# A change to a kernel

A Trainium2 kernel in raw Bass. Each change is traced through the code before it is run; then its result is given, and at the end why.

## The inputs

From the reference program:

~~~python
D_MODEL = 1024
BATCH = 1
SEQ = 512
DEPTH = 1
DEC_BATCH = 8
DEC_SEQ = 1
PAST_LEN = 4096
PAGE_SIZE = 128
N_META = 16
D_MIX = 2 * D_MODEL
SSD_WIDTH = D_MODEL // 1
SSD_HEAD_DIM = 64
SSD_HEADS = SSD_WIDTH // SSD_HEAD_DIM
SSD_GROUPS = 2
SSD_HPG = SSD_HEADS // SSD_GROUPS
SSD_STATE = 128
SSD_CONV = 4
SSD_CHUNK = 128
SSD_CONV_DIM = SSD_WIDTH + 2 * SSD_GROUPS * SSD_STATE
S5_WIDTH = D_MIX - SSD_WIDTH
S5_GROUP_CH = 16
S5_GROUPS = S5_WIDTH // S5_GROUP_CH
S5_STATE = 64
IN_COLS = SSD_WIDTH + SSD_CONV_DIM + SSD_HEADS + S5_WIDTH
MOE_GROUPS = 4
MOE_EPG = 8
MOE_EXPERTS = MOE_GROUPS * MOE_EPG
MOE_TOP_K = 2
MOE_D_FF = 512
EPS = 1e-6
kernel_name = 'hymba_ssd_s5_hiermoe_step'
~~~

The reference program's inputs, by name, type and shape:

~~~text
x_prompt: float32 [1, 512, 1024]
x_sample: float32 [8, 1, 1024]
state_ssd_conv: float32 [1, 8, 3, 1536]
state_ssd_ssm: float32 [1, 8, 16, 64, 128]
state_s5_re: float32 [1, 8, 64, 64]
state_s5_im: float32 [1, 8, 64, 64]
meta_tokens: float32 [16, 1024]
norm_mix: float32 [1, 1024]
w_in: float32 [1, 1024, 3600]
conv_w: float32 [1, 4, 1536]
conv_b: float32 [1, 1536]
dt_bias: float32 [1, 16]
a_log: float32 [1, 16]
d_ssd: float32 [1, 16]
ssd_norm: float32 [1, 1024]
s5_a_re: float32 [1, 64, 64]
s5_a_im: float32 [1, 64, 64]
s5_log_dt: float32 [1, 64]
s5_b_re: float32 [1, 64, 64, 16]
s5_b_im: float32 [1, 64, 64, 16]
s5_c_re: float32 [1, 64, 16, 64]
s5_c_im: float32 [1, 64, 16, 64]
s5_d: float32 [1, 64, 16]
w_glu: float32 [1, 1024, 1024]
b_glu: float32 [1, 1024]
s5_norm: float32 [1, 1024]
w_out: float32 [1, 2048, 1024]
norm_ffn: float32 [1, 1024]
router_coarse_w: float32 [1, 1024, 4]
router_coarse_b: float32 [1, 4]
router_fine_w: float32 [1, 4, 1024, 8]
router_fine_b: float32 [1, 4, 8]
w_gate: float32 [1, 32, 1024, 512]
w_up: float32 [1, 32, 1024, 512]
w_down: float32 [1, 32, 512, 1024]
norm_final: float32 [1024]
~~~

## The kernel

This version passes the check below. Parts that the changes do not touch are left out, as marked.

~~~python
from contextlib import ExitStack
import numpy as np
import concourse.bass as bass
from concourse import mybir
F32 = mybir.dt.float32
F32R = mybir.dt.float32r
BF16 = mybir.dt.bfloat16
I32 = mybir.dt.int32
ACT = mybir.ActivationFunctionType
ALU = mybir.AluOpType
AX = mybir.AxisListType
P = 128
D = 1024
KD = D // P
SEQ = 512
META = 16
NP_ = META + SEQ
NS = 8
N = NP_ + NS
SPLIT = 264
HALVES = ((0, SPLIT), (SPLIT, N))
TT = [(i * P, min(P, N - i * P)) for i in range(5)]
NT = N - META
HALF = NT // 2
HALVES_T = ((META, META + HALF), (META + HALF, N))
TR = [(i * P, min(P, NT - i * P)) for i in range(5)]
REST = TR[4][1]
CH = [(i * P, min(P, NP_ - i * P)) for i in range(5)]
EPS = 1e-6
HEADS, HD, NSTATE, CONV = 16, 64, 128, 4
XBC = 12
G5, C5, S5 = 64, 16, 64
J = 8
NC5 = NP_ // J
COL_S0 = NC5 + 1
COL_S7 = COL_S0 + NS
UC = COL_S7 + NS
WIN = 96
YC = COL_S7
E, EPG, EG, FF = 32, 8, 4, 512
T = 64
MAXT = E + (2 * NT) // (T + 1)
IDXC = 56
TURN = 19
RING = 2
LAST = (4, 0, 1, 2, 3)
WBUF = 3
BCW = 516
E_LOOP = E // WBUF
PF_GMIX, PF_CW, PF_CB, PF_D, PF_GSSD, PF_GS5, PF_BGLU, PF_ALOG, PF_N = 0, 8, 56, 68, 76, 84, 92, 100, 108
C_ID, C_TRI, C_SGN, C_M0, C_M1, C_VAL, C_TOK, C_IO, C_N = 0, 128, 256, 257, 258, 259, 264, 269, 333
MAGIC = 12582912.0
ABSENT = 4096.0
TWO_PI_HI, TWO_PI_MID = 6.28125, 0.0019340515136718750
TWO_PI_LO = 2 * np.pi - TWO_PI_HI - TWO_PI_MID
PI_F = 3.1415925
def build(nc, a):
    ctx = ExitStack()
    with ctx:
        def sb(name, shape, dt=F32):
            return ctx.enter_context(nc.sbuf_tensor("sb_" + name, shape, dt))
        def sem(name):
            return ctx.enter_context(nc.semaphore(name))
        def scratch(name, shape, dt=F32):
            return nc.dram_tensor(name, shape, dt, kind="Internal").ap()
        u_scr = scratch("u_scr", [D, N])
        y_scr = scratch("y_scr", [D, N])
        bc_scr = scratch("bc_scr", [NS, BCW])
        x_scr = scratch("x_scr", [NT, D])
        sum_scr = scratch("sum_scr", [NT, D])
        arena_at = -(-nc.sbuf_base // 32) * 32
        arena = sb("arena", [P, 47408])
        def rounded(name, off, *shape):
            return nc.alloc_sbuf_tensor_at("sb_" + name, [P, *shape], F32R, offset=arena_at + 4 * off)
        def part(off, *shape, p=(0, P)):
            n = int(np.prod(shape))
            v = arena[p[0]:p[1], off:off + n]
            if len(shape) == 1:
                return v
            names = "abcd"[:len(shape)]
            return v.rearrange(f"p ({' '.join(names)}) -> p {' '.join(names)}",
                               **{k: s for k, s in zip(names, shape)})
# ... lines 83 to 90 left out
        U = part(14944, 5328)
# ... lines 92 to 96 left out
        VT = [part(o, 32, J, C5) for o in (29488, 34352)]
# ... lines 98 to 107 left out
        def tv(i):
            return part(tmp + G5 * i, G5)
# ... lines 110 to 130 left out
        sig = part(30832, KD, N)
        sq4, sqsum = part(8208, 4, NT), [part(44016 + NT * i, NT) for i in range(2)]
        root_b = sqsum
        wo = [part(14944, KD, 512), part(4096, KD, 512)]
# ... lines 135 to 142 left out
        Wd_to = [part(o + 8192, 2, 2 * D) for o in W_off]
        xg = [part(4288 + 1024 * i, D, p=(0, T)) for i in range(RING)]
        xst = part(8384, D, p=(0, T))
        xt = part(9408, KD, T)
        ht = part(9920, 2, P)
        Lt = part(4288, NT, p=(0, 36))
        xs = [part(o, D) for o in (4824, 5848, 6872, 19040, 20064)]
        first = part(21088, D, p=(0, T))
        g8 = part(10344, KD)
        rt = [8208]
        def small(*shape):
            rt[0] += int(np.prod(shape))
            return part(rt[0] - int(np.prod(shape)), *shape)
# ... lines 156 to 165 left out
        G = [part(10352 + 2048 * i, 2, D) for i in range(5)]
# ... lines 167 to 175 left out
        x1 = [part(1024 * i, D) for i in range(4)] + [kxf[:, 0:D]]
        x1T = [part(19040 + NT * d, NT) for d in range(6)] + [kxf[:, D + NT * u:D + NT * u + NT] for u in range(2)]
        sqx = kxf[:, D + 2 * NT:D + 3 * NT]
        iomv = kxf[:, 2 * D + 608:2 * D + 608 + 5 * E].rearrange("p (i e) -> p i e", e=E)
        oh_row = kxf[:, D:D + 10 * T].rearrange("p (a t) -> p a t", t=T)
        oh_tile, oh_tok = (kxf[:, D + 10 * T + 10 * IDXC * i:D + 10 * T + 10 * IDXC * (i + 1)].rearrange(
            "p (a t) -> p a t", t=IDXC) for i in range(2))
        yo = [kxf[0:T, D + 1024 * u:D + 1024 * u + 1024] for u in range(2)]
        s5b = sb("s5b", [P, 14 * G5])
        Aj = s5b[:, 0:4 * G5].rearrange("p (o a g) -> p o a g", o=2, a=2)
        sst = s5b[:, 4 * G5:12 * G5].rearrange("p (b g) -> p b g", b=NS)
        rec = s5b[:, 12 * G5:14 * G5].rearrange("p (a g) -> p a g", a=2)
        sqx_sum = s5b[:, 0:NT]
        sg, hh = (sst.rearrange("p b g -> p (b g)")[:, 256 * i:256 * i + 256] for i in range(2))
        ncp = sb("ncp", [P, XBC, CONV - 1])
# ... lines 191 to 201 left out
        ssum = sb("ssum", [P, 5])
        tok_of = sb("tok_of", [T, IDXC], I32)
        gate_of = sb("gate_of", [P, IDXC])
        idc = [sb(f"idc{i}", [T, 1], I32)[:] for i in range(RING)]
        rwc = [sb(f"rwc{i}", [T, 1], I32)[:] for i in range(2)]
        cum = sb("cum", [1, E + 1], I32)
        gate = sb("gate", [P, 2, 5])
        onb = sb("onb", [P, 2, P], BF16)
        ps = ctx.enter_context(nc.psum_tensor("ps", [P, 8, 512], F32))
        ident = cst[:, C_ID:C_ID + P]
        tri = cst[:, C_TRI:C_TRI + P]
        def bc(ap, axis, n):
            v = ap.unsqueeze(axis)
            return v.broadcast_to([*v.shape[:axis], n, *v.shape[axis + 1:]])
        ld_x = [sem(f"ld_x{i}") for i in range(2)]
        ld_const, ld_s5, ld_stk, ld_misc = sem("ld_const"), sem("ld_s5"), sem("ld_stk"), sem("ld_misc")
# ... lines 218 to 242 left out
        y_mm, y_ev, st_mm, st_ev, ssm_out = (sem(x) for x in (
            "y_mm", "y_ev", "st_mm", "st_ev", "ssm_out"))
        ds_mm, ds_ev, ea_out, bcs_mm, bcs_ev = (sem(x) for x in ("ds_mm", "ds_ev", "ea_out", "bcs_mm", "bcs_ev"))
        h0s_ld = [sem(f"h0s_ld{i}") for i in range(2)]
        h0s_st = [sem(f"h0s_st{i}") for i in range(2)]
        bc_st, bc_ld = sem("bc_st"), sem("bc_ld")
        hn_done, hdec_done = sem("hn_done"), sem("hdec_done")
        zs_done, gt_done, ys_done = sem("zs_done"), sem("gt_done"), sem("ys_done")
        yraw_ld, smv_done = [sem(f"yraw_ld{i}") for i in range(2)], sem("smv_done")
        gelu_done, y2_done = sem("gelu_done"), sem("y2_done")
        wo_ld = [sem(f"wo_ld{i}") for i in range(2)]
        wo_hid, wo_lod, yh_done = sem("wo_hid"), sem("wo_lod"), sem("yh_done")
        x1_ld, o_mm, o_ev = sem("x1_ld"), sem("o_mm"), sem("o_ev")
        moe_ld, xs_sq, xs_done, xs_st, xroot_done, x1t_mm, x1t_ev, lg_mm, sq_free = (
            sem(x) for x in ("moe_ld", "xs_sq", "xs_done", "xs_st", "xroot_done", "x1t_mm",
                             "x1t_ev", "lg_mm", "sq_free"))
        r_in, r_out, hot_done, rank_mm, slot_done, oh_done, tab_mm, tab_ev = (sem(x) for x in (
            "r_in", "r_out", "hot_done", "rank_mm", "slot_done", "oh_done", "tab_mm", "tab_ev"))
        wg_ld = [sem(f"wg_ld{i}") for i in range(WBUF)]
        wu_ld = [sem(f"wu_ld{i}") for i in range(WBUF)]
        wd_ld = [sem(f"wd_ld{i}") for i in range(WBUF)]
        gath = [sem(f"gath{i}") for i in range(RING)]
        idc_done, staged, xtr, xev, gmm, umm, silu, hr, htr, hev, dmm, yev = (sem(x) for x in (
            "idc_done", "staged", "xtr", "xev", "gmm", "umm", "silu", "hr", "htr", "hev", "dmm", "yev"))
        rwc_done, yst, yo_free = sem("rwc_done"), sem("yst"), sem("yo_free")
        sum_st = sem("sum_st")
        gy = [sem(f"gy{i}") for i in range(5)]
        fo_done, wr_done = sem("fo_done"), sem("wr_done")
        gsrc = a["w_gate"].rearrange("e (p k) n -> e p k n", k=KD)
        usrc = a["w_up"].rearrange("e (p k) n -> e p k n", k=KD)
        dsrc = a["w_down"].rearrange("e (r p j) n -> e p r (j n)", r=2, j=2)
        def conv_tile(i):
            return 8 + i if i < 4 else i - 4
        def conv_dst(i):
            return xcB[:, i, :] if i < 4 else xcX[:, i - 4, :]
        NW = 36
        def wide_bank(w):
            return 0 if 20 <= w < 27 else 2 * (w % 2)
        def tile_bound(eng, i, least):
            return eng.value_load(cum[0:1, i], min_val=least, max_val=MAXT)
        block = ctx.enter_context(nc.Block())
        @block.sync
        def _(sp):
            sp.dma_start(part(tmp, 3, G5), a["s5p"].rearrange("p (a g) -> p a g", a=3)).then_inc(ld_s5, 16)
            sp.dma_start(pf[:], a["pf"]).then_inc(ld_const, 16)
            sp.dma_start(cst[:], a["consts"]).then_inc(ld_const, 16)
            for i in range(2):
                sp.dma_start(xT[:, 4 * i:4 * i + 4, :],
                             a["xT"].rearrange("p (k n) -> p k n", k=KD)[:, 4 * i:4 * i + 4, :]).then_inc(ld_x[i], 16)
# ... lines 292 to 301 left out
            def ring_load(w):
                sp.wait_ge(wide_done, w - 2)
                src = a["wi"][w] if w < 28 else a["wglu"][w - 28]
                sp.dma_start(ring[w % 3], src.rearrange("p (k n) -> p k n", k=KD)).then_inc(ring_full[w % 3], 16)
# ... lines 306 to 310 left out
            def u_loads(half):
                for s in range(2):
                    sp.wait_ge(u_st[s], 32 * (half + 1))
                gs = slice(32 * half, 32 * half + 32)
                for j in range(J):
                    sp.dma_start(Ug[16 * j:16 * j + 16, gs, 0:NC5], usrc5[j][:, gs]).then_inc(u_ld[half], 16)
                sp.dma_start(Ug[0:16, gs, COL_S0:COL_S0 + NS], us5[:, gs]).then_inc(u_ld[half], 16)
                sp.dma_start(Ug[16 * (J - 1):16 * J, gs, COL_S7:COL_S7 + NS], us5[:, gs]).then_inc(u_ld[half], 16)
# ... lines 319 to 327 left out
            def toeplitz(r):
                for j in range(J):
                    sp.dma_start(Tm[16 * j:16 * j + 16, r::4, j:J, :],
                                 Kx[32 * r:32 * r + 16, :, 0:J - j, :]).then_inc(t_ld, 16)
# ... lines 332 to 348 left out
            def y_store(half):
                sp.wait_ge(y5_ev, 8 * half + 8)
                gs = slice(32 * half, 32 * half + 32)
                for j in range(J):
                    sp.dma_start(ydst[j][:, gs], Ug[16 * j:16 * j + 16, gs, 0:NC5]).then_inc(y5_st[half], 16)
                sp.dma_start(ysdst[:, gs], Ug[0:16, gs, COL_S0:COL_S0 + NS]).then_inc(y5_st[half], 16)
            def y_load(half):
                sp.dma_start(yraw[:, 4 * half:4 * half + 4],
                             y_scr.rearrange("(k p) n -> p k n", p=P)[:, 4 * half:4 * half + 4]).then_inc(yraw_ld[half], 16)
# ... lines 358 to 369 left out
            def wo_load(q):
                sp.dma_start(wo[q % 2], wsrc[:, 8 * (q // 2):8 * (q // 2) + 8,
                                             512 * (q % 2):512 * (q % 2) + 512]).then_inc(wo_ld[q % 2], 16)
# ... lines 373 to 380 left out
            xsrc = a["xT"].rearrange("p (k n) -> p k n", k=KD)
            sp.dma_start(part(19040, 6, NT), xsrc[:, 0:6, META:N]).then_inc(x1_ld, 16)
            sp.dma_start(kxf[:, D:D + 2 * NT].rearrange("p (k n) -> p k n", k=2), xsrc[:, 6:8, META:N]).then_inc(x1_ld, 16)
            sp.wait_ge(y2_done, 8)
            sp.wait_ge(wide_done, NW)
# ... lines 386 to 388 left out
            sp.wait_ge(ms_done, 3)
            sp.dma_start(gf, a["gffn"].rearrange("(k p) -> p k", p=P), allow_slow_non_contiguous=True).then_inc(moe_ld, 16)
            sp.dma_start(g8, a["gffn"].rearrange("(p k) -> p k", k=KD)).then_inc(moe_ld, 16)
            sp.dma_start(wr, a["wr"].rearrange("p (k n) -> p k n", k=KD)).then_inc(moe_ld, 16)
# ... lines 393 to 406 left out
            for i, (t0, n) in enumerate(TR):
                sp.dma_start(sum_scr[t0:t0 + n, :], x1[i][0:n]).then_inc(sum_st, 16)
            sp.wait_ge(xtr, 2)
            sp.dma_start(Wd_to[2], dsrc[2]).then_inc(wd_ld[2], 16)
            sp.wait_ge(slot_done, 1)
            def load_expert(s, gate_src, up_src, down_src, before):
                done = tile_bound(sp, before, 1)
                sp.wait_ge(gmm, done)
                sp.dma_start(Wg[s], gate_src).then_inc(wg_ld[s], 16)
                sp.wait_ge(umm, done)
                sp.dma_start(Wu[s], up_src).then_inc(wu_ld[s], 16)
                sp.wait_ge(dmm, done + 1)
                sp.dma_start(Wd_to[s], down_src).then_inc(wd_ld[s], 16)
            with sp.Fori(1, E_LOOP) as ep:
                for s in range(WBUF):
                    e = ep * WBUF + s
                    load_expert(s, *(w[bass.ds(e, 1)].rearrange("a p k n -> (a p) k n") for w in (gsrc, usrc, dsrc)),
                                bass.ds(e - (WBUF - 1), 1))
            for e in range(E_LOOP * WBUF, E):
                load_expert(e % WBUF, gsrc[e], usrc[e], dsrc[e], slice(e - WBUF + 1, e - WBUF + 2))
            done = tile_bound(sp, slice(E_LOOP * WBUF, E_LOOP * WBUF + 1), 1)
            sp.wait_ge(dmm, done + 1)
            sp.dma_start(gfin, a["gfin"].partition_broadcast(P)).then_inc(moe_ld, 16)
            rows_done = tile_bound(sp, slice(E, E + 1), E)
            sp.wait_ge(yst, rows_done * 16)
            for i in LAST:
                t0, n = TR[i]
                sp.dma_start(G[i][0:n, 0], sum_scr[t0:t0 + n, :]).then_inc(gy[i], 16)
            for j, i in enumerate(LAST):
                t0, n = TR[i]
                sp.wait_ge(fo_done, j + 1)
                sp.dma_start(a["o_y"][META + t0:META + t0 + n, :], G[i][0:n, 0]).then_inc(outs, 16)
            sp.wait_ge(s5_out, 32)
            sp.wait_ge(ssm_out, 16)
            sp.wait_ge(outs, 16 * 8)
        @block.gpsimd
        def _(pl):
            cnt = [0]
            def link(ins):
                cnt[0] += 1
                ins.then_inc(pool, 1)
                pl.wait_ge(pool, cnt[0])
            nc.gpsimd.memset(U, 0.0).then_inc(u_zero, 1)
            pl.wait_ge(vt_mm, 8)
            HA = part(HA_off, 76, G5)
            nc.gpsimd.memset(HA[:, 75], 0.0)
            link(nc.gpsimd.memset(HA[:, 0], 0.0))
            pl.dma_start(HA[:, COL_S0:COL_S0 + NS].rearrange("p b g -> p (b g)"),
                         a["h0s5"].rearrange("r s b -> (r s) b")).then_inc(h0_ld, 16)
# ... lines 456 to 458 left out
            for c in range(NC5):
                here, nxt = HA[:, c], HA[:, c + 1]
                link(nc.gpsimd.tensor_tensor(rec[:, 0], Aj[:, 0, 0], here, ALU.mult))
                link(nc.gpsimd.tensor_tensor(rec[lo, 1], Aj[hi, 0, 1], here[hi], ALU.mult))
                link(nc.gpsimd.tensor_tensor(rec[hi, 1], Aj[lo, 0, 1], here[lo], ALU.mult))
                link(nc.gpsimd.tensor_tensor(nxt, nxt, rec[:, 0], ALU.add))
                link(nc.gpsimd.tensor_tensor(nxt, nxt, rec[:, 1], ALU.add))
            h0v = HA[:, COL_S0:COL_S0 + NS]
            link(nc.gpsimd.tensor_tensor(smp, bc(Aj[:, 1, 0], 1, NS), h0v, ALU.mult))
            link(nc.gpsimd.tensor_tensor(sst[:], sst[:], smp, ALU.add))
            link(nc.gpsimd.tensor_tensor(smp[lo], bc(Aj[hi, 1, 1], 1, NS), h0v[hi], ALU.mult))
            link(nc.gpsimd.tensor_tensor(smp[hi], bc(Aj[lo, 1, 1], 1, NS), h0v[lo], ALU.mult))
            nc.gpsimd.tensor_tensor(sst[:], sst[:], smp, ALU.add).then_inc(h_done, 1)
            pl.wait_ge(h_done, 1)
            pl.dma_start(a["o_s5p"].rearrange("r s g -> (r s) g"), HA[:, NC5]).then_inc(s5_out, 16)
            pl.dma_start(a["o_s5s"].rearrange("r s g -> (r s) g"), sst[:].rearrange("p b g -> p (b g)")).then_inc(s5_out, 16)
            hin = a["ssm_in"].rearrange("b (i q) n -> b q i n", q=P)
            hout = a["o_ssm_s"].rearrange("b (i q) n -> b q i n", q=P)
            pl.wait_ge(y5_mm, 8)
            for b in range(4, NS):
                pl.dma_start(h0b[b], hin[b]).then_inc(h0s_ld[1], 16)
            pl.wait_ge(ea_out, 1)
            pl.wait_ge(y5_mm, 16)
            pl.wait_ge(bc_st, 16)
            pl.wait_ge(s5_out, 32)
            pl.dma_start(bcf, bc_scr.rearrange("b c -> (b c)").partition_broadcast(P)).then_inc(bc_ld, 16)
            for b in range(2):
                pl.dma_start(h0b[b], hin[b]).then_inc(h0s_ld[0], 16)
            pl.wait_ge(bc_ld, 16)
            pl.wait_ge(h0s_ld[0], 32)
            pl.wait_ge(y5_st[1], 16 * 9)
            for b in range(2, 4):
                pl.dma_start(h0b[b], hin[b]).then_inc(h0s_ld[0], 16)
            for b in range(NS):
                pl.wait_ge(hn_done, b + 1)
                if b >= 2:
                    pl.wait_ge(h0s_st[b % 2], 16 * (b // 2))
                pl.dma_start(hout[b], h0b[b]).then_inc(h0s_st[b % 2], 16)
            pl.wait_ge(tab_ev, 1)
            pl.wait_ge(xs_st, 80)
            for u in (1, 0):
                nc.gpsimd.indirect_dma_start(xg[u], None, x_scr, bass.IndirectOffsetOnAxis(ap=tok_of[:, u:u + 1], axis=0),
                                             bounds_check=NT - 1, oob_is_err=False).then_inc(gath[u], 16)
            pl.wait_ge(sum_st, 80)
            pl.wait_ge(gath[0], 16)
            nt = tile_bound(pl, slice(E, E + 1), E)
            with pl.Fori(0, (nt + RING - 1) // RING) as it:
                for u in range(RING):
                    pl.wait_ge(staged, it * RING + u + 1)
                    pl.nop(nofuse=True)
                    nc.gpsimd.tensor_copy(idc[u], tok_of[:, bass.ds(it * RING + u + RING, 1)]).then_inc(idc_done, 1)
                    pl.wait_ge(idc_done, it * RING + u + 1)
                    pl.nop(nofuse=True)
                    nc.gpsimd.indirect_dma_start(xg[u], None, x_scr, bass.IndirectOffsetOnAxis(ap=idc[u], axis=0),
                                                 bounds_check=NT - 1, oob_is_err=False).then_inc(gath[u], 16)
                    pl.wait_ge(yev, it * RING + u + 2)
                    pl.nop(nofuse=True)
                    nc.gpsimd.tensor_copy(rwc[u % 2], tok_of[:, bass.ds(it * RING + u, 1)]).then_inc(rwc_done, 1)
                    pl.wait_ge(rwc_done, it * RING + u + 1)
                    pl.nop(nofuse=True)
                    nc.gpsimd.indirect_dma_start(sum_scr, bass.IndirectOffsetOnAxis(ap=rwc[u % 2], axis=0), yo[u % 2], None,
                                                 bounds_check=NT - 1, oob_is_err=False, compute_op=ALU.add).then_inc(yst, 16)
                    pl.wait_ge(yst, (it * RING + u) * 16 + 16)
                    pl.nop(nofuse=True)
                    pl.sem_inc(yo_free, 1)
            for u in range(RING):
                pl.wait_ge(gath[u], ((nt + RING - 1) // RING) * 16 + 16)
            pl.nop(nofuse=True)
        @block.tensor
        def _(pe):
            mm = nc.tensor.matmul
            def wide(w):
                src = xgm if w < 2 else xn if w < 28 else yg
                pe.wait_ge(ring_full[w % 3], 16 * (w // 3 + 1))
                b0 = wide_bank(w)
                if 21 <= w <= 26:
                    pe.wait_ge(wide_free[(w - 1) % 2], (w - 1) // 2 + 1)
                elif w >= 2:
                    pe.wait_ge(wide_free[w % 2], w // 2)
                for k in range(KD):
                    if w == 0:
                        pe.wait_ge(xn_done, k + 1)
                    if w == 2:
                        pe.wait_ge(xn_done, KD + k + 1)
                    if w == 28:
                        pe.wait_ge(gelu_done, k + 1)
                    for h, (t0, t1) in enumerate(HALVES if w < 20 else HALVES_T):
                        last = mm(ps[:, b0 + h, 0:t1 - t0], ring[w % 3][:, k, :], src[:, k, t0:t1],
                                  start=k == 0, stop=k == KD - 1)
                last.then_inc(wide_done, 1)
            def mean_square(src, done, each, tiles=KD):
                for k in range(tiles):
                    if each is not None:
                        pe.wait_ge(each, k + 1)
                    for h, (t0, t1) in enumerate(HALVES):
                        last = mm(ps[:, 4 + h, 0:t1 - t0], ones[:], src[:, k, t0:t1], start=k == 0, stop=k == tiles - 1)
                last.then_inc(done, 1)
            def v_transposes(half):
                pe.wait_ge(vt_done, half + 1)
                for rd in range(8 * half, 8 * half + 8):
                    if rd >= 4:
                        pe.wait_ge(vt_ev, rd - 3)
                    for q in range(4):
                        last = nc.tensor.transpose(ps[:, 4 + rd % 4, q * P:(q + 1) * P],
                                                   VT[half][:, (4 * rd + q) % 32].rearrange("p j c -> p (j c)"), ident)
                    last.then_inc(vt_mm, 1)
            def state_inputs(rd):
                if rd % 8 == 0:
                    pe.wait_ge(u_ld[rd // 8], 160)
                if rd >= 2:
                    pe.wait_ge(v_ev, rd - 1)
                for q in range(4):
                    g = 4 * rd + q
                    last = mm(ps[:, 4 + rd % 2, q * WIN:q * WIN + UC], Vm[g // 32][:, g % 32], U[:, g * UC:g * UC + UC],
                              start=True, stop=True)
                last.then_inc(v_mm, 1)
            wide(0)
# ... lines 576 to 588 left out
            for gq in range(16):
                for r in range(4):
                    g = 4 * gq + r
                    last = mm(ps[32 * r:32 * r + 32, 4 + gq // 4, (gq % 4) * P:(gq % 4) * P + P],
                              Bb[:, g * C5:(g + 2) * C5], Wp[:, g, 0:J, :], start=True, stop=True)
            last.then_inc(k_mm, 1)
            for w in (10, 11):
# ... lines 596 to 618 left out
            for rd in range(16):
                if rd >= 2:
                    pe.wait_ge(lc_ev, rd - 1)
                for q in range(4):
                    g = 4 * rd + q
                    last = mm(ps[:, 4 + rd % 2, q * WIN:q * WIN + YC], Tm[:, g], U[:, g * UC:g * UC + YC],
                              start=True, stop=True)
                last.then_inc(lc_mm, 1)
            pe.wait_ge(dt_done, 1)
            pe.wait_ge(dt_ev, 2)
            pe.wait_ge(bcs_ev, 1)
            for c, (t0, n) in enumerate(CH):
                mm(ps[0:n, 7, 32 * c:32 * c + 16], tri[0:n, 0:n], dav[0:n, c, :], start=True, stop=True)
                last = mm(ps[:, 7, 32 * c + 16:32 * c + 32], ones[0:n, :], dav[0:n, c, :], start=True, stop=True)
            last.then_inc(cs_mm, 1)
            for w in range(17, 20):
                wide(w)
            for h in range(HEADS):
                r, i = h % 2, h // 2
                last = mm(ps[64 * r:64 * r + 64, 6, 256 + i * NS:256 + (i + 1) * NS],
                          dtv[0:24, 4, h:h + 1].broadcast_to([24, HD]), cst[0:24, C_ID + 16:C_ID + 24],
                          start=True, stop=True)
            last.then_inc(ds_mm, 1)
            HAv = arena[:, HA_off:HA_off + WIN * G5].rearrange("p (c g) -> p g c", g=G5)
            def state_outputs(first, n):
                pe.wait_ge(h_done, 1)
                for rd in range(first, first + n):
                    if rd >= 2:
                        pe.wait_ge(y5_ev, rd - 1)
                    for q in range(4):
                        g = 4 * rd + q
                        last = mm(ps[:, 2 + rd % 2, q * WIN:q * WIN + YC], Wp[:, g, 1:J + 1, :], HAv[:, g, 0:YC],
                                  start=True, stop=True)
                    last.then_inc(y5_mm, 1)
            def ssd_a(c):
# ... lines 654 to 661 left out
                for g in range(2):
                    last = mm(ps[0:n, 7, g * P:g * P + n], xcB[:, g, t0:t0 + n], xcB[:, 2 + g, t0:t0 + n],
                              start=True, stop=True)
                last.then_inc(sa_mm, 1)
            def ssd_b(c):
                n = CH[c][1]
                pe.wait_ge(d_done, c + 1)
                for i in range(4):
                    if i >= 2:
                        pe.wait_ge(l_exp, 4 * c + i - 1)
                    mm(ps[0:n, 2 + i % 2, 0:4 * n], strict[0:n, 0:n], Dm[0:n, 4 * i:4 * i + 4, 0:n],
                       start=True, stop=True).then_inc(cb_mm, 1)
            def ssd_y_off(c):
                t0, n = CH[c]
                for g in range(2):
                    pe.wait_ge(l_exp, 4 * c + 3 + g)
                    mm(ps[0:n, 2 + g, :], xcB[:, 2 + g, t0:t0 + n], Hs[:, 8 * g:8 * g + 8, :],
                       start=True, stop=True).then_inc(yo_mm, 1)
            def ssd_c(c):
                n = CH[c][1]
# ... lines 682 to 684 left out
                for i in range(8):
                    if i % 4 == 0:
                        pe.wait_ge(m_done, 2 * c + 1 + i // 4)
                    for r in range(2):
                        h = 2 * i + r
                        y_half = ps[64 * r:64 * r + 64, 4 + i // 4, (i % 4) * P:(i % 4) * P + n]
                        if c:
                            mm(y_half, Yo[0:n, h, :], ident[0:n, 0:n], start=True, stop=False)
                        last = mm(y_half, xdt[0:n, h, :], Lm[0:n, h, 0:n], start=c == 0, stop=True)
                last.then_inc(y_mm, 1)
                pe.wait_ge(sa_eva, c + 1)
                for g in range(2):
                    last = mm(ps[:, 6 + g, :], btok[0:n, g, :], xde[0:n, 8 * g:8 * g + 8, :], start=True, stop=True)
                last.then_inc(st_mm, 1)
            pe.wait_ge(de_in, 1)
# ... lines 700 to 741 left out
            def root_sums(i):
                pe.wait_ge(sqt_done, i + 1)
                for h in range(2):
                    last = mm(ps[:, 4 + h, 0:HALF], ones[:], sqsum[i][:, HALF * h:HALF * h + HALF], start=True, stop=True)
                last.then_inc(ms_done, 1)
            def x1_turn(d):
                pe.wait_ge(o_ev, 9 + d)
                if d >= 2:
                    pe.wait_ge(x1t_ev, d - 1)
                for i in range(4):
                    last = nc.tensor.transpose(ps[:, 4 + d % 2, i * P:(i + 1) * P], x1T[d][:, i * P:(i + 1) * P], ident)
                last.then_inc(x1t_mm, 1)
            def logits(d):
                if d == 0:
                    pe.wait_ge(wr_done, 1)
                for h in range(2):
                    last = mm(ps[0:36, 6 + h, 0:HALF], wr[:, d, :], x1T[d][:, HALF * h:HALF * h + HALF],
                              start=d == 0, stop=d == KD - 1)
                if d == KD - 1:
                    last.then_inc(lg_mm, 1)
# ... lines 762 to 800 left out
            for i, (t0, n) in enumerate(TR):
                last = mm(ps[0:n, 1, i:i + 1], sqx_sum[:, t0:t0 + n], ones[:, 0:1], start=True, stop=True)
            last.then_inc(ms_done, 1)
            pe.wait_ge(o_ev, 16)
            logits(7)
            pe.wait_ge(sq_done, 4 * KD)
            for i, (t0, n) in enumerate(TR):
                last = mm(ps[0:n, 3, i:i + 1], sqx[:, t0:t0 + n], ones[:, 0:1], start=True, stop=True)
            last.then_inc(ms_done, 1)
            pe.wait_ge(x1t_ev, 8)
# ... lines 811 to 818 left out
            def keep_busy(n):
                for _ in range(n):
                    mm(ps[:, 6, 0:256], ones[:], cst[:, 0:256], start=True, stop=True)
# ... lines 822 to 843 left out
            def x_turn(rows_):
                for k in range(KD):
                    last = nc.tensor.transpose(ps[:, 2, k * T:(k + 1) * T], rows_[:, k::KD], cst[0:T, C_ID:C_ID + T])
                last.then_inc(xtr, 1)
# ... lines 848 to 853 left out
            def x_transposes(q):
                pe.wait_ge(staged, q + 1)
                pe.nop(nofuse=True)
                x_turn(xst)
            def expert(s, turn, q0, q1):
                with pe.Fori(q0, q1) as q:
                    pe.wait_ge(xev, q + 1)
                    pe.wait_ge(wg_ld[s], turn * 16 + 16)
                    pe.wait_ge(silu, q + 1)
                    for k in range(KD):
                        for r in range(2):
# ... lines 865 to 881 left out
                    pe.wait_ge(wd_ld[s], turn * 16 + 16)
                    pe.wait_ge(yev, q + 1)
                    for k in range(4):
                        for r in range(2):
# ... lines 886 to 896 left out
            pe.sem_inc(xtr, RING - 1)
            pe.wait_ge(yev, tile_bound(pe, slice(E, E + 1), E) + 1)
            pe.sem_inc(gmm, RING - 1)
            pe.sem_inc(dmm, RING - 1)
        @block.scalar
        def _(ac):
            act_ = nc.scalar.activation
            cnt = [0]
            def link(ins):
                cnt[0] += 1
                ins.then_inc(act, 1)
                ac.wait_ge(act, cnt[0])
# ... lines 909 to 921 left out
            def send_u(w):
                ac.wait_ge(wide_free[w % 2], w // 2 + 1)
                ac.dma_start(u_scr[w * P:(w + 1) * P, :], uD[w % 2]).then_inc(u_st[w % 2], 16)
            def evac_u(w):
                ac.wait_ge(wide_done, w + 1)
                if w >= 2:
                    ac.wait_ge(u_st[w % 2], 16 * (w // 2))
                b0 = 2 * (w % 2)
                dst = uD[w % 2]
                dj = dst[:, 0:NP_].rearrange("p (j m) -> p j m", j=J)
                act_(dj[:, :, 0:33], ps[:, b0, 0:SPLIT].rearrange("p (m j) -> p j m", j=J), ACT.Copy)
                act_(dj[:, :, 33:66], ps[:, b0 + 1, 0:SPLIT].rearrange("p (m j) -> p j m", j=J), ACT.Copy)
                act_(dst[:, NP_:N], ps[:, b0 + 1, SPLIT:N - SPLIT], ACT.Copy).then_inc(wide_free[w % 2], 1)
                send_u(w)
# ... lines 936 to 948 left out
            def conv_silu(i):
                ac.wait_ge(conv_done, i + 1)
                dst = conv_dst(i)
                act_(dst, dst, ACT.Silu).then_inc(silu_done, 1)
            def v_evac(rd):
                ac.wait_ge(vt_mm, rd + 1)
                act_(Vm[rd // 8][:, 4 * (rd % 8):4 * (rd % 8) + 4],
                     ps[:, 4 + rd % 4, :].rearrange("p (q x) -> p q x", q=4), ACT.Copy).then_inc(vt_ev, 1)
            def states_evac(rd):
                ac.wait_ge(v_mm, rd + 1)
                src = ps[:, 4 + rd % 2, 0:4 * WIN].rearrange("p (q c) -> p q c", q=4)
                act_(part(HA_off, 76, G5)[:, 1:67, 4 * rd:4 * rd + 4].rearrange("p c g -> p g c"), src[:, :, 0:NC5], ACT.Copy)
                act_(sst[:, :, 4 * rd:4 * rd + 4].rearrange("p c g -> p g c"), src[:, :, COL_S7:COL_S7 + NS],
                     ACT.Copy).then_inc(v_ev, 1)
# ... lines 963 to 1006 left out
            def decays(c):
                n = CH[c][1]
                for h in range(HEADS):
                    last = act_(Dm[0:n, h, 0:n], tri[0:n, 0:n], ACT.Copy, scale=dav[0:n, c, h:h + 1])
                last.then_inc(d_done, 1)
# ... lines 1012 to 1020 left out
            def segment_exp(c):
                n = CH[c][1]
                for i in range(4):
                    ac.wait_ge(cb_mm, 4 * c + i + 1)
                    act_(Lm[0:n, 4 * i:4 * i + 4, 0:n], ps[0:n, 2 + i % 2, 0:4 * n].rearrange("p (h l) -> p h l", h=4),
                         ACT.Exp).then_inc(l_exp, 1)
# ... lines 1027 to 1031 left out
            def z_evac(w):
                ac.wait_ge(wide_done, w + 1)
                b0 = wide_bank(w)
                for h, (t0, t1) in enumerate(HALVES_T):
                    last = act_(zT[:, w - 20, t0:t1], ps[:, b0 + h, 0:HALF], ACT.Copy)
                last.then_inc(wide_free[w % 2], 1)
            def b_tokens(c):
                n = CH[c][1]
                ac.wait_ge(sa_mm, c + 1)
                act_(btok[0:n], ps[0:n, 6, 0:2 * P].rearrange("p (a q) -> p a q", a=2), ACT.Copy).then_inc(sa_eva, 1)
            def sample_decay(b):
                ac.wait_ge(smv_done, b + 1)
                for i in range(8):
                    last = act_(h0b[b][:, i], h0b[b][:, i], ACT.Copy, scale=eA[:, i, b:b + 1])
                last.then_inc(hdec_done, 1)
# ... lines 1047 to 1065 left out
            def high_part(i, src, gcol, k):
                act_(y_hi[i][:, k, META:], src[:, k, META:], ACT.Copy, scale=pf[:, gcol + k:gcol + k + 1]).then_inc(yh_done, 1)
            def square(i, src, k):
                if k == 0 and i:
                    ac.wait_ge(sqt_done, i)
                if k == 4:
                    ac.wait_ge(sq_free, i + 1)
                act_(sq4[:, k % 4, :], src[:, k, META:], ACT.Square).then_inc(sq_done, 1)
            def root_wide(i):
                ac.wait_ge(root_in, i + 2)
                act_(root_b[i], root_b[i], ACT.Sqrt).then_inc(root_out, 1)
            def wo_high(q):
                ac.wait_ge(wo_ld[q % 2], 16 * (q // 2 + 1))
                act_(wo_hi[q % 2][:], wo[q % 2], ACT.Copy).then_inc(wo_hid, 1)
# ... lines 1080 to 1131 left out
            def x1_square(d):
                ac.wait_ge(o_ev, 9 + d)
                if 2 <= d < 7:
                    ac.wait_ge(sq_free, 1 + d)
                if d == 7:
                    ac.wait_ge(sqt_done, 3)
                act_(sqx if d else sqx_sum, x1T[d], ACT.Square).then_inc(sq_done, 1)
            def x1_rows(d):
                ac.wait_ge(x1t_mm, d + 1)
                for i in range(4):
                    last = act_(x1[i][:, d * P:(d + 1) * P], ps[:, 4 + d % 2, i * P:(i + 1) * P], ACT.Copy)
                last.then_inc(x1t_ev, 1)
# ... lines 1144 to 1157 left out
            ac.wait_ge(lg_mm, 1)
            act_(Lt.rearrange("p (h n) -> p h n", h=2), ps[0:36, 6:8, 0:HALF], ACT.Copy).then_inc(x1t_ev, 1)
            ac.wait_ge(root_in, 4)
            act_(ssum[:], ssum[:], ACT.Sqrt).then_inc(root_out, 1)
            x1_rows(7)
            ac.wait_ge(ssm_out, 16)
            ac.wait_ge(x1t_mm, 9)
            for h in range(2):
                last = act_(x1[4][0:REST, 512 * h:512 * h + 512], ps[0:REST, h, :], ACT.Copy)
            last.then_inc(x1t_ev, 1)
            ac.wait_ge(xroot_done, 1)
            ac.wait_ge(x1t_ev, 10)
            for i, (t0, n) in enumerate(TR):
                act_(xs[i][0:n], x1[i][0:n], ACT.Copy, scale=ssum[0:n, i:i + 1]).then_inc(xs_done, 1)
                ac.wait_ge(xs_done, i + 1)
                ac.dma_start(x_scr[t0:t0 + n, :], xs[i][0:n, :]).then_inc(xs_st, 16)
            ac.wait_ge(r_in, 1)
            act_(rexp, rexp, ACT.Exp).then_inc(r_out, 1)
            ac.wait_ge(r_in, 2)
            act_(rdif, rdif, ACT.Exp).then_inc(r_out, 1)
            ac.wait_ge(x1t_mm, 10)
            act_(first[:, 0:512], ps[0:64, 4, :], ACT.Copy).then_inc(x1t_ev, 1)
            ac.wait_ge(slot_done, 1)
            nt = tile_bound(ac, slice(E, E + 1), E)
            for s_, v_ in ((silu, 1), (yev, 1), (yo_free, 2)):
                ac.sem_inc(s_, v_)
            ac.wait_ge(tab_mm, 2)
            act_(gate_of[0:64], ps[0:T, 5, 0:IDXC], ACT.Copy)
            link(act_(gate_of[64:128], ps[0:T, 5, 0:IDXC], ACT.Copy))
            ac.wait_ge(xtr, 2)
            ac.sem_inc(staged, 1)
            with ac.Fori(0, (nt + RING - 1) // RING) as it:
                for u in range(RING):
                    q = it * RING + u
                    ac.wait_ge(silu, q + 1)
                    ac.wait_ge(gmm, q + 1)
                    ac.wait_ge(hr, q + 1)
                    act_(sg, ps[:, 0, 0:256], ACT.Silu).then_inc(silu, 1)
                    ac.wait_ge(staged, q + 1)
                    ac.wait_ge(xtr, q + 2)
                    ac.wait_ge(gath[(u + 1) % RING], it * 16 + 16 + 16 * ((u + 1) // RING))
                    act_(xst, xg[(u + 1) % RING], ACT.Copy).then_inc(staged, 1)
                    ac.wait_ge(dmm, q + 2)
                    ac.wait_ge(yo_free, q + 1)
                    act_(yo[u % 2][:, 0:512], ps[0:64, 4, :], ACT.Copy, scale=gate_of[0:64, bass.ds(q, 1)])
                    act_(yo[u % 2][:, 512:1024], ps[64:128, 4, :], ACT.Copy,
                         scale=gate_of[64:128, bass.ds(q, 1)]).then_inc(yev, 1)
                ac.nop(nofuse=True)
            ac.nop(nofuse=True)
            act_(sqx_sum[:, 0:1], ones[:, 0:1], ACT.Sqrt)
            for j in range(6):
                if j < 5:
                    i = LAST[j]
                    n = TR[i][1]
                    ac.wait_ge(gy[i], 16)
                    act_(G[i][0:n, 1], G[i][0:n, 0], ACT.Square, accum_out=ssum[0:n, i:i + 1]).then_inc(xs_sq, 1)
                if j:
                    i = LAST[j - 1]
                    ac.wait_ge(root_in, 4 + j)
                    act_(ssum[:, i:i + 1], ssum[:, i:i + 1], ACT.Sqrt).then_inc(root_out, 1)
        @block.vector
        def _(dv):
            V = nc.vector
            cnt = [0]
            def link(ins):
                cnt[0] += 1
                ins.then_inc(dve, 1)
                dv.wait_ge(dve, cnt[0])
            def tt(o, x, y, op):
                link(V.tensor_tensor(o, x, y, op))
            def ts(o, x, s1, s2, op0, op1=None):
                if op1 is None:
                    link(V.tensor_scalar(o, x, s1, None, op0))
                else:
                    link(V.tensor_scalar(o, x, s1, s2, op0, op1))
            def stt(o, x, s, y, op0, op1):
                link(V.scalar_tensor_tensor(o, x, s, y, op0, op1))
# ... lines 1235 to 1252 left out
            def root(rms, want):
                for h, (t0, t1) in enumerate(HALVES):
                    last = V.tensor_scalar(rms[:, t0:t1], ps[:, 4 + h, 0:t1 - t0], 1.0 / D, EPS, ALU.mult, ALU.add)
                last.then_inc(root_in, 1)
                dv.wait_ge(root_out, want)
                link(V.reciprocal(rms, rms))
# ... lines 1259 to 1271 left out
            def scaled_u(w):
                dv.wait_ge(wide_done, w + 1)
                b0 = 2 * w
                dj = uD[w][:, 0:NP_].rearrange("p (j m) -> p j m", j=J)
                rj = rms0[:, 0:NP_].rearrange("p (m j) -> p j m", j=J)
                for h in range(2):
                    V.tensor_tensor(dj[:, :, 33 * h:33 * h + 33], ps[:, b0 + h, 0:SPLIT].rearrange("p (m j) -> p j m", j=J),
                                    rj[:, :, 33 * h:33 * h + 33], ALU.mult)
                V.tensor_tensor(uD[w][:, NP_:N], ps[:, b0 + 1, SPLIT:N - SPLIT], rms0[:, NP_:N],
                                ALU.mult).then_inc(wide_free[w], 1)
# ... lines 1282 to 1349 left out
            def conv(i):
# ... lines 1351 to 1362 left out
                V.tensor_copy(ncs[:, f], sm[:, :, 3]).then_inc(conv_done, 1)
            for s_ in range(2):
                dv.wait_ge(u_st[s_], 64)
            conv(0)
            conv(1)
# ... lines 1368 to 1428 left out
            def sample_c(b):
                dv.wait_ge(bc_ld, 16)
                dv.wait_ge(h0s_ld[b // 4], 32 if b < 2 else 64)
                tt(smv.rearrange("p (g i) n -> p g i n", g=2), bc(bcb[b][:, 2:4], 2, 4),
                   h0b[b].rearrange("p (g i) n -> p g i n", g=2), ALU.mult)
                V.tensor_reduce(ysm[:, b, :], smv, AX.X, ALU.add).then_inc(smv_done, 1)
                dv.wait_ge(smv_done, b + 1)
            def sample_update(b):
                dv.wait_ge(hdec_done, b + 1)
                for i in range(8):
                    last = V.scalar_tensor_tensor(h0b[b][:, i], bcb[b][:, i // 4], xds[:, i, b:b + 1], h0b[b][:, i],
                                                  ALU.mult, ALU.add)
                last.then_inc(hn_done, 1)
            Ug = U[:, 0:G5 * UC].rearrange("p (g c) -> p g c", g=G5)
            def s5_add(first):
                for rd in range(first, first + 8):
                    dv.wait_ge(y5_mm, rd + 1)
                    o = Ug[:, 4 * rd:4 * rd + 4, 0:YC]
                    V.tensor_tensor(o, o, ps[:, 2 + rd % 2, 0:4 * WIN].rearrange("p (q c) -> p q c", q=4)[:, :, 0:YC],
                                    ALU.add).then_inc(y5_ev, 1)
            def off_diagonal(c, n):
                for g in range(2):
                    dv.wait_ge(yo_mm, 2 * c - 1 + g)
                    V.tensor_tensor(Yo[0:n, 8 * g:8 * g + 8, :],
                                    ps[0:n, 2 + g, :].rearrange("p (h d) -> p h d", d=HD),
                                    bc(dE[0:n, c, 0, 8 * g:8 * g + 8], 2, HD), ALU.mult).then_inc(yo_ev, 1)
                for g in range(2):
                    hs = Hs[:, 8 * g:8 * g + 8, :]
                    tt(hs, hs, bc(dE[:, c, 1, 8 * g:8 * g + 8], 2, HD), ALU.mult)
# ... lines 1458 to 1514 left out
            def root_square(i):
                dv.wait_ge(ms_done, i + 2)
                for h in range(2):
                    last = V.tensor_scalar(root_b[i][:, HALF * h:HALF * h + HALF], ps[:, 4 + h, 0:HALF], 1.0 / D, EPS,
                                           ALU.mult, ALU.add)
                last.then_inc(root_in, 1)
            def root_inverse(i):
                dv.wait_ge(root_out, i + 2)
                link(V.reciprocal(root_b[i], root_b[i]))
            def low_parts(i, src, gcol):
                if i == 0:
                    dv.wait_ge(sq_done, KD * 2)
                for k in range(KD):
                    dv.wait_ge(yh_done, 8 * i + k + 1)
                    V.scalar_tensor_tensor(y_lo[i][:, k, META:], src[:, k, META:], pf[:, gcol + k:gcol + k + 1],
                                           y_hi[i][:, k, META:].bitcast(F32), ALU.mult, ALU.subtract).then_inc(ys_done, 1)
            def sum_first(i):
                dv.wait_ge(sq_done, KD * (i + 1) + 4)
                tt(sq4[:, 0:2], sq4[:, 0:2], sq4[:, 2:4], ALU.add)
                V.tensor_tensor(sqsum[i], sq4[:, 0], sq4[:, 1], ALU.add).then_inc(sq_free, 1)
            def sum_second(i):
                dv.wait_ge(sq_done, KD * (i + 2))
                tt(sq4[:, 0:2], sq4[:, 0:2], sq4[:, 2:4], ALU.add)
                tt(sqsum[i], sqsum[i], sq4[:, 0], ALU.add)
                V.tensor_tensor(sqsum[i], sqsum[i], sq4[:, 1], ALU.add).then_inc(sqt_done, 1)
            def gate_product(k):
                dv.wait_ge(wide_free[k % 2], (28 + k) // 2 + 1)
                V.tensor_tensor(sig[:, k, META:], sig[:, k, META:], yg[:, k, META:], ALU.mult).then_inc(y2_done, 1)
            def wo_low(q):
                dv.wait_ge(wo_hid, q + 1)
                V.tensor_tensor(wo_lo[q % 2][:], wo[q % 2], wo_hi[q % 2][:].bitcast(F32), ALU.subtract).then_inc(wo_lod, 1)
# ... lines 1546 to 1563 left out
            def pair(v):
                return v.rearrange("p (h n) -> p h n", h=2)
            def project_out(o):
                q, d = o // 4, o % 8
                dv.wait_ge(o_mm, o + 1)
                src = ps[:, 2 * (o % 2):2 * (o % 2) + 2, 0:HALF]
                if q < 2:
                    if o:
                        dv.wait_ge(o_ev, o)
                    tt(pair(sqx), src, pair(root_b[0]), ALU.mult)
                    src = pair(sqx)
                V.tensor_tensor(pair(x1T[d]), pair(x1T[d]), src, ALU.add).then_inc(o_ev, 1)
            def scale_s5(h):
                V.tensor_tensor(sig[:, 4 * h:4 * h + 4, META:], sig[:, 4 * h:4 * h + 4, META:], bc(root_b[1], 1, 4),
                                ALU.mult).then_inc(y2_done, 4)
            def x1_sum(d):
                dv.wait_ge(sq_done, 3 * KD + d + 1)
                V.tensor_tensor(sqx_sum, sqx_sum, sqx, ALU.add).then_inc(sqt_done if d == 6 else sq_free, 1)
# ... lines 1582 to 1638 left out
            def best(m, hot):
                link(V.tensor_reduce(m, masked, AX.X, ALU.max))
                tt(hit, masked, bc(m, 2, E), ALU.is_equal)
                tt(hit, hit, iomv, ALU.mult)
                link(V.tensor_reduce(r5, hit, AX.X, ALU.min))
                tt(hot, io32, bc(r5, 2, E), ALU.is_equal)
# ... lines 1645 to 1675 left out
            tt(oh_tile, bc(flat(stf), 2, IDXC), bc(io64[:, 0:IDXC], 1, 10), ALU.is_equal)
            V.tensor_tensor(oh_tok, oh_tile, bc(flat(below), 2, IDXC), ALU.mult).then_inc(oh_done, 1)
            dv.wait_ge(r_out, 2)
            link(V.tensor_reduce(rm, rexp, AX.X, ALU.add))
# ... lines 1680 to 1684 left out
            by_pair = oh_tile.rearrange("p (i k) t -> p i k t", k=2)
            V.tensor_tensor(by_pair, by_pair, bc(gate[:].rearrange("p k i -> p i k"), 3, IDXC), ALU.mult).then_inc(oh_done, 1)
            dv.wait_ge(x1t_mm, 10)
            V.tensor_copy(first[:, 512:1024], ps[64:128, 4, :]).then_inc(x1t_ev, 1)
            dv.wait_ge(tab_mm, 1)
            V.tensor_scalar(tok_of[:], ps[0:T, 6, 256:256 + IDXC], -1.0, ABSENT, ALU.mult, ALU.add).then_inc(tab_ev, 1)
            dv.wait_ge(oh_done, 2)
            dv.wait_ge(xtr, 2)
# ... lines 1693 to 1696 left out
            with dv.Fori(0, nt) as q:
                dv.wait_ge(silu, q + 2)
                dv.wait_ge(umm, q + 1)
                dv.wait_ge(htr, q + 1)
# ... lines 1701 to 1708 left out
            def mean_square(j):
                s_ = ssum[:, LAST[j]:LAST[j] + 1]
                dv.wait_ge(xs_sq, j + 1)
                V.tensor_scalar(s_, s_, 1.0 / D, EPS, ALU.mult, ALU.add).then_inc(root_in, 1)
            dv.wait_ge(moe_ld, 80)
            mean_square(0)
# ... lines 1715 to 1723 left out
def kernel(**inputs):
# ... lines 1725 to 1729 left out
    def feat(v):
        v = v.reshape(v.shape[0] // P, P, -1)
        return np.ascontiguousarray(v.transpose(1, 0, 2)).reshape(P, -1)
    def tiles(w):
        w = w.reshape(KD, P, w.shape[1] // P, P)
        return np.ascontiguousarray(w.transpose(2, 1, 0, 3)).reshape(w.shape[2], P, KD * P)
# ... lines 1736 to 1778 left out
    a = {k: nc.dram_tensor(k, v.shape, mybir.dt.from_np(v.dtype), kind="ExternalInput").ap() for k, v in ins.items()}
    a |= {k: nc.dram_tensor(k, s, F32, kind="ExternalOutput").ap() for k, s in outs.items()}
# ... lines 1781 to 1796 left out
~~~

## The check

Each version is built for the chip and then run in the instruction-level simulator with its race detector on. The run must end, and the outputs must be finite and agree with the reference within bounds. A version can fail by a data race, a semaphore race, a deadlock, NaN or inf, wrong values, a read of memory that it has not written, or a refusal by the build. The simulator fills memory that was never written with NaN and refuses most reads of bytes that still belong to an earlier tile. The race detector takes semaphore waits and drains, with what follows from them, as order. Queue order serves between TensorE's matmuls and transposes, except in the row-tile case below; on another engine it does not order a compute instruction's write after an earlier compute instruction's read, whatever the distance. It also counts as data races, when nothing orders them, two engines on one PSUM bank and 32-partition quadrant, reads included; two matmuls from different row tiles of one tiling mode into one bank and quadrant; and two Pool instructions in which different Q7 cores both read or both write the same 16 partitions, the cores being counted from each operand's start partition. A wait on an engine's compute instruction covers its earlier compute instructions. Most reads of SBUF or PSUM bytes last written under another tensor's name are refused, padding included.

## Change 1, to the kernel above

~~~diff
--- before.py
+++ after.py
@@ -42,7 +42,7 @@
 MAXT = E + (2 * NT) // (T + 1)
 IDXC = 56
 TURN = 19
-RING = 2
+RING = 4
 LAST = (4, 0, 1, 2, 3)
 WBUF = 3
 BCW = 516
@@ -428,7 +428,7 @@
             sp.wait_ge(dmm, done + 1)
             sp.dma_start(gfin, a["gfin"].partition_broadcast(P)).then_inc(moe_ld, 16)
             rows_done = tile_bound(sp, slice(E, E + 1), E)
-            sp.wait_ge(yst, rows_done * 16)
+            sp.wait_ge(yst, rows_done * 16 + 16)
             for i in LAST:
                 t0, n = TR[i]
                 sp.dma_start(G[i][0:n, 0], sum_scr[t0:t0 + n, :]).then_inc(gy[i], 16)
@@ -496,11 +496,13 @@
                 pl.dma_start(hout[b], h0b[b]).then_inc(h0s_st[b % 2], 16)
             pl.wait_ge(tab_ev, 1)
             pl.wait_ge(xs_st, 80)
-            for u in (1, 0):
+            for u in (1, 2, 3, 0):
                 nc.gpsimd.indirect_dma_start(xg[u], None, x_scr, bass.IndirectOffsetOnAxis(ap=tok_of[:, u:u + 1], axis=0),
                                              bounds_check=NT - 1, oob_is_err=False).then_inc(gath[u], 16)
             pl.wait_ge(sum_st, 80)
             pl.wait_ge(gath[0], 16)
+            nc.gpsimd.indirect_dma_start(sum_scr, bass.IndirectOffsetOnAxis(ap=tok_of[:, IDXC - 1:IDXC], axis=0), xg[0], None,
+                                         bounds_check=NT - 1, oob_is_err=False, compute_op=ALU.add).then_inc(yst, 16)
             nt = tile_bound(pl, slice(E, E + 1), E)
             with pl.Fori(0, (nt + RING - 1) // RING) as it:
                 for u in range(RING):
@@ -515,14 +517,14 @@
                     pl.nop(nofuse=True)
                     nc.gpsimd.tensor_copy(rwc[u % 2], tok_of[:, bass.ds(it * RING + u, 1)]).then_inc(rwc_done, 1)
                     pl.wait_ge(rwc_done, it * RING + u + 1)
-                    pl.nop(nofuse=True)
-                    nc.gpsimd.indirect_dma_start(sum_scr, bass.IndirectOffsetOnAxis(ap=rwc[u % 2], axis=0), yo[u % 2], None,
-                                                 bounds_check=NT - 1, oob_is_err=False, compute_op=ALU.add).then_inc(yst, 16)
                     pl.wait_ge(yst, (it * RING + u) * 16 + 16)
                     pl.nop(nofuse=True)
                     pl.sem_inc(yo_free, 1)
+                    nc.gpsimd.indirect_dma_start(sum_scr, bass.IndirectOffsetOnAxis(ap=rwc[u % 2], axis=0), yo[u % 2], None,
+                                                 bounds_check=NT - 1, oob_is_err=False, compute_op=ALU.add).then_inc(yst, 16)
             for u in range(RING):
                 pl.wait_ge(gath[u], ((nt + RING - 1) // RING) * 16 + 16)
+            pl.wait_ge(yst, ((nt + RING - 1) // RING) * RING * 16 + 16)
             pl.nop(nofuse=True)
         @block.tensor
         def _(pe):
@@ -1179,7 +1181,7 @@
             act_(first[:, 0:512], ps[0:64, 4, :], ACT.Copy).then_inc(x1t_ev, 1)
             ac.wait_ge(slot_done, 1)
             nt = tile_bound(ac, slice(E, E + 1), E)
-            for s_, v_ in ((silu, 1), (yev, 1), (yo_free, 2)):
+            for s_, v_ in ((silu, 1), (yev, 1), (yo_free, 1)):
                 ac.sem_inc(s_, v_)
             ac.wait_ge(tab_mm, 2)
             act_(gate_of[0:64], ps[0:T, 5, 0:IDXC], ACT.Copy)
~~~

### Trace

1. Hunks, in order.
- `RING` goes from 2 to 4: `xg`, `idc`, `gath`, loop trip counts, and the `RING - 1` increments.
- SP waits `yst` at `rows_done * 16 + 16`.
- The first gathers become `(1, 2, 3, 0)`. A new accumulating scatter reads `tok_of[:, 55:56]` and `xg[0]`, targets `sum_scr`, and adds 16 to `yst`.
- The loop's scatter moves below the `yst` wait and the `yo_free` increment. A last `yst` wait is added.
- The `yo_free` seed drops from 2 to 1.

2. Does four-deep `xg` fit? The slots start at 4288, 5312, 6336 and 7360; the last ends at 8384, where `xst` begins. Slots 2 and 3 cover parts of `xs[1]` and `xs[2]` (5848 to 7896) and the `small` words from 8208. The gathers follow `tab_ev` 1 and `xs_st` 80. The first covers earlier VectorE work, including its `r_out` wait on ScalarE; the second covers the stores out of `xs`. The printed accesses are closed; some small names are left out.

3. Do column indices stay in range? `NT` is 520 and `MAXT` = 32 + 1040 // 65 = 48. The largest gather column is 47 + 4 = 51, below 56. Column 55 is no tile, so its table sum is 0 and `tok_of` gives 4096 there, above `NT - 1`. The new scatter adds nothing to `sum_scr`, so values stay right.

4. Gather turns: at q=0 `staged` is 1, and column 4 goes to `xg[0]`. ScalarE at q=0 needs `gath[1]` 16; at q=3 it needs `gath[0]` 32, which the q=0 gather supplies. At q=47 it needs `gath[0]` 16*11+32 = 208: one initial plus twelve loop gathers. `idc[0]` is rewritten at q=4 after `staged` 5, itself after that gather landed. These close.

5. Output turns: at q=0 Pool waits `yst` 16 (the dummy), makes `yo_free` 2, and scatters `yo[0]`. ScalarE at q=1 needs `yo_free` 2 and fills unused `yo[1]`. At q=2 it needs 3, given after `yst` 32, so scatter 0 has left `yo[0]`. At q=47, `yst` 768 covers scatter 46. `rwc[0]` is rewritten at q=2 after the q=1 wait finished scatter 0. Only one scatter is in flight in the loop, so accumulates are serial.

6. Trips past `nt`: up to three on ScalarE and Pool. PE raises `xtr`, `gmm` and `dmm` by 3. For q=nt+2, `xtr` must be nt+4. A two-slot version raised each by 1, so the counts follow. The matching `hr` increment lies in left-out lines. SP waits for the dummy plus `nt` scatters; surplus scatters may overlap its `sum_scr` reads, but all their indices are absent.

7. Is the dummy's source safe? It reads `xg[0]` after `pl.wait_ge(gath[0], 16)`, so the write before it is ordered. The next writer is the q=0 gather into `xg[u]`, u=0. Between them stand `pl.wait_ge(staged, it * RING + u + 1)`, value 1, and `pl.wait_ge(idc_done, it * RING + u + 1)`, value 1. ScalarE seeds `staged` after `xtr` 2, which does not depend on `yst`. `idc_done` comes from a Pool copy, not from the DMA. The first `yst` wait, 16, stands after the gather and after `pl.wait_ge(yev, it * RING + u + 2)`.

8. Could the shared queue close that? The Trainium skill's DMA page makes the completion semaphore the ordering an author has; sharing an engine or queue is no substitute, and nothing orders DMAs across the 16 engines. It grants only that an earlier descriptor on one ring has finished reading when a later one completes. The check takes waits and drains as order, and off TensorE refuses queue order for a compute instruction's write after an earlier compute instruction's read. So a read of `xg[0]` and a write of `xg[0]` stand unordered by any wait or drain. Every index of the dummy is out of bounds, so the bytes matter to no value; if skipped rows count as no access, the pair vanishes. The Trainium skill does not say.

9. The counts, space and values close. The dummy scatter against the first loop gather on `xg[0]` is met on every schedule, before any surplus scatter. The forecast is a data race there, with doubt about whether skipped rows are counted.

Verdict before the run: it fails with a data race (chance of passing: 40 in 100).

### Result

The version passed the check. It also gave the right result on a Trainium2 chip.

## Why change 1 passed

A near version failed with a semaphore race:

~~~text
SemaphoreRace: Activation (I-6482) waits for semaphore $244 yst >= 16, which can be met by Pool (I-1177) (incremented it to 16) and also by Pool (I-1180) (incremented it to 32): on hardware the wait may pass after either.
~~~

From that version to this one (the hunks that bear on the fault; 2 others are left out):

~~~diff
--- before.py
+++ after.py
@@ -502,7 +502,6 @@
             pl.wait_ge(sum_st, 80)
             pl.wait_ge(gath[0], 16)
-            for u in range(2):
-                nc.gpsimd.indirect_dma_start(sum_scr, bass.IndirectOffsetOnAxis(ap=tok_of[:, IDXC - 1:IDXC], axis=0), xg[0], None,
-                                             bounds_check=NT - 1, oob_is_err=False, compute_op=ALU.add).then_inc(yst, 16)
+            nc.gpsimd.indirect_dma_start(sum_scr, bass.IndirectOffsetOnAxis(ap=tok_of[:, IDXC - 1:IDXC], axis=0), xg[0], None,
+                                         bounds_check=NT - 1, oob_is_err=False, compute_op=ALU.add).then_inc(yst, 16)
             nt = tile_bound(pl, slice(E, E + 1), E)
             with pl.Fori(0, (nt + RING - 1) // RING) as it:
@@ -519,11 +518,12 @@
                     nc.gpsimd.tensor_copy(rwc[u % 2], tok_of[:, bass.ds(it * RING + u, 1)]).then_inc(rwc_done, 1)
                     pl.wait_ge(rwc_done, it * RING + u + 1)
-                    pl.wait_ge(yst, (it * RING + u) * 16 + 32)
+                    pl.wait_ge(yst, (it * RING + u) * 16 + 16)
                     pl.nop(nofuse=True)
+                    pl.sem_inc(yo_free, 1)
                     nc.gpsimd.indirect_dma_start(sum_scr, bass.IndirectOffsetOnAxis(ap=rwc[u % 2], axis=0), yo[u % 2], None,
                                                  bounds_check=NT - 1, oob_is_err=False, compute_op=ALU.add).then_inc(yst, 16)
             for u in range(RING):
                 pl.wait_ge(gath[u], ((nt + RING - 1) // RING) * 16 + 16)
-            pl.wait_ge(yst, ((nt + RING - 1) // RING) * RING * 16 + 32)
+            pl.wait_ge(yst, ((nt + RING - 1) // RING) * RING * 16 + 16)
             pl.nop(nofuse=True)
         @block.tensor
@@ -1182,5 +1182,5 @@
             ac.wait_ge(slot_done, 1)
             nt = tile_bound(ac, slice(E, E + 1), E)
-            for s_, v_ in ((silu, 1), (yev, 1)):
+            for s_, v_ in ((silu, 1), (yev, 1), (yo_free, 1)):
                 ac.sem_inc(s_, v_)
             ac.wait_ge(tab_mm, 2)
@@ -1201,5 +1201,5 @@
                     act_(xst, xg[(u + 1) % RING], ACT.Copy).then_inc(staged, 1)
                     ac.wait_ge(dmm, q + 2)
-                    ac.wait_ge(yst, q * 16 + 16)
+                    ac.wait_ge(yo_free, q + 1)
                     act_(yo[u % 2][:, 0:512], ps[0:64, 4, :], ACT.Copy, scale=gate_of[0:64, bass.ds(q, 1)])
                     act_(yo[u % 2][:, 512:1024], ps[64:128, 4, :], ACT.Copy,
~~~

The riskiest place is `yst`, which counts accumulating DMAs. The near version issued two fillers under `for u in range(2)` and had ScalarE wait `ac.wait_ge(yst, q * 16 + 16)`. At q=0 that is 16, and both fillers could be in flight. The message names Pool I-1177 (to 16) and I-1180 (to 32); likely these are the two fillers, since the first loop scatter waited for 32.

The rule is the message's: a wait must not be one that either of two unordered increments can meet. The Trainium skill's DMA page agrees: two DMAs in flight must not share a semaphore on which a wait is to count only one of them.

Now there is one filler, and `pl.wait_ge(yst, (it * RING + u) * 16 + 16)` precedes every scatter: 16 at q=0, 32 at q=1, 768 at q=47. One DMA at a time counts on `yst`. ScalarE waits instead on `yo_free`, seeded with 1 and raised by `pl.sem_inc(yo_free, 1)` after the Pool wait. That first increment follows `yev` 2, so it follows ScalarE's q=0 wait. At q=2 ScalarE needs 3, given after `yst` 32, so scatter 0 has left `yo[0]`.

The filler's `xg[0]` operand is harmless to the values because every index is 4096 against `bounds_check=NT - 1`.

The trace in hindsight. Step 9 went wrong in its forecast. Step 7 correctly found no wait between the filler's completion and the q=0 gather into `xg[0]`. Step 8 then concluded "So a read of `xg[0]` and a write of `xg[0]` stand unordered", and step 9 called it met on every schedule, assuming that a skipped row still counts as a read.

Step 8 likely held the answer: an earlier descriptor on one ring has finished reading when a later one completes, and both DMAs are on Pool's queue and cover the same 64 partitions of `xg[0]`. Column 55 lies past all tiles, so `tok_of` is `ABSENT`, 4096, above 519, and `oob_is_err=False` drops the rows. If a dropped row is also not read, there are no source bytes for the gather to overwrite. Step 8 saw this escape and step 9 ranked the fault first regardless. The message does not state how the simulator treats skipped rows, so this reading is not shown; the near version kept the same kind of filler and stopped on a semaphore race, which does not settle it.

The counts in steps 3 to 5 recount correctly, and step 5 had already closed the real risk.

To carry over. When DMAs share a counting semaphore and a wait counts only some of them, check that each of the others is issued after that wait or after a wait for the counted ones; other engines can also be handed a separate count raised after such a wait.
